# A change to a kernel

A Trainium2 kernel in Tile. Each change is traced through the code before it is run; then its result is given, and at the end why.

## The inputs

From the reference program:

~~~python
D_MODEL = 1024
BATCH = 1
SEQ = 1024
DEPTH = 1
GLA_HEADS = 4
GLA_DK = 64
GLA_DV = 128
GLA_KEY_W = GLA_HEADS * GLA_DK
GLA_VAL_W = GLA_HEADS * GLA_DV
GLA_GATE_RANK = 16
GLA_GATE_NORMALIZER = 16.0
GLA_CHUNK = 64
POOL_GROUPS = 4
POOL_WINDOWS = (2, 4, 8, 16)
POOL_W = D_MODEL // 2
POOL_GW = POOL_W // POOL_GROUPS
IN_WIDTHS = (GLA_KEY_W, GLA_KEY_W, GLA_VAL_W, GLA_VAL_W, GLA_GATE_RANK, POOL_W, D_MODEL, D_MODEL)
D_IN = sum(IN_WIDTHS)
N_GROUPS = 4
EXPERTS_PER_GROUP = 8
N_EXPERTS = N_GROUPS * EXPERTS_PER_GROUP
TOP_K_IN_GROUP = 2
D_EXPERT = 256
MOE_BLOCK = 128
NORM_EPS = 1e-6
MIX_WIDTH = D_MODEL
CONV_WIDTH = MIX_WIDTH // 2
ATTN_HEADS = 8
HEAD_DIM = (MIX_WIDTH - CONV_WIDTH) // ATTN_HEADS
ATTN_WIDTH = ATTN_HEADS * HEAD_DIM
CONV_K = 3
DILATED_CONFIGS = ((128, 1), (512, 4), (2048, 16))
Q_BLOCK = 128
NUM_BUCKETS = 32
MAX_DISTANCE = 1024
EPS = 1e-6
NEG = -1e30
_drawn_inputs = setup_inputs
def setup_inputs(seed=0):
    out = dict(first_inputs(seed))
    for name, value in second_inputs(seed + 1).items():
        if name != "x":
            out[name + "_2"] = value
    return out
def setup_inputs(seed=0):
    import zlib
    import numpy as np
    out = dict(_drawn_inputs(seed))
    spreads = {}
    factors = {'b_router_group': 7.763,
     'b_router_expert': 3.416,
     'conv_b_2': 8.0,
     'q_norm_w_2': 8.0,
     'k_norm_w_2': 8.0,
     'rel_bias_2': 3.091}
    for name, (base, spread) in spreads.items():
        noise = np.random.default_rng([zlib.crc32(name.encode()), seed]).standard_normal(out[name].shape)
        drawn = base * np.exp(spread * noise) if base else spread * noise
        out[name] = __import__('jax').numpy.asarray(drawn.astype(out[name].dtype))
    for name, factor in factors.items():
        out[name] = (out[name] * factor).astype(out[name].dtype)
    return out
~~~

## The kernel

This version passes the check below. Parts that the changes do not touch are left out, as marked.

~~~python
import heapq
import math
from contextlib import ExitStack
import numpy as np
import concourse.bass as bass
import concourse.tile as tile
from concourse import mybir
from concourse.masks import make_identity
from concourse._compat import with_exitstack
F32 = mybir.dt.float32
F32R = mybir.dt.float32r
BF16 = mybir.dt.bfloat16
I32 = mybir.dt.int32
AF = mybir.ActivationFunctionType
OP = mybir.AluOpType
AX = mybir.AxisListType
P = 128
T = 1024
D = 1024
NT = T // P
KC = D // P
EPS = 1e-6
BIG = 1e30
NE = 32
NOB = 21
CAP = 96
QD = 5
D1, D2, D3, D4, D5, D6 = 1, 2, 2, 1, 1, 1
LASTB = 5
NX = 1
AHEAD, FA, KEEP = 5, 3, 2
DILS = (1, 4, 16)
SKEW = 384
NBUCKET = 32
RSQRT_MAGIC = 0x5F3759DF
class Later:
    def __init__(self):
        self.now = 0
        self.n = 0
        self.queue = []
    def at(self, delay, fn):
        heapq.heappush(self.queue, (self.now + delay, self.n, fn))
        self.n += 1
    def step(self, n=1):
        for _ in range(n):
# ... lines 46 to 52 left out
def first_then_second_block(ctx: ExitStack, tc: tile.TileContext, a: dict, out: bass.AP):
    nc = tc.nc
    V, A, G, PE, SY = nc.vector, nc.scalar, nc.gpsimd, nc.tensor, nc.sync
    late = Later()
    C = ctx.enter_context(tc.tile_pool(name="const", bufs=1))
    S = ctx.enter_context(tc.tile_pool(name="small", bufs=2))
    B = ctx.enter_context(tc.tile_pool(name="blocks", bufs=1))
    PS = ctx.enter_context(tc.tile_pool(name="psum", bufs=8, space=bass.MemoryType.PSUM))
# ... lines 61 to 68 left out
    NBLK, NWR, NWH, NEW, NRB = 26, 4, 3, 0, 19
    def blk(name, shape=(P, 2, 512), dtype=F32):
        return B.tile(list(shape), dtype, name=name, tag="blk", bufs=NBLK)
    def psum(shape, name="ps"):
        t = PS.tile([P, 512], F32, name=name, tag="ps")
        n = int(np.prod(shape[1:]))
        v = t[: shape[0], :n]
        if len(shape) == 3:
            v = v.rearrange("p (a b) -> p a b", a=shape[1])
        elif len(shape) == 4:
            v = v.rearrange("p (a b c) -> p a b c", a=shape[1], b=shape[2])
        return v
    def rsqrt(x, n):
        y = S.tile([P, n], F32, name="rsq_y", tag=f"rsy{n}", bufs=6)
        u = S.tile([P, n], F32, name="rsq_u", tag=f"rsu{n}", bufs=3)
        V.tensor_scalar(y.bitcast(I32), x.bitcast(I32), 1, None, op0=OP.logical_shift_right)
        V.tensor_scalar(y.bitcast(I32), y.bitcast(I32), -1, RSQRT_MAGIC, op0=OP.mult, op1=OP.add)
        for _ in range(3):
            V.scalar_tensor_tensor(u, y, -0.5, y, op0=OP.mult, op1=OP.mult)
            V.tensor_mul(u, u, x)
            V.scalar_tensor_tensor(y, u, 1.5, y, op0=OP.add, op1=OP.mult)
        return y
    def mean_rstd(ss, n, width):
        V.tensor_scalar(ss, ss, 1.0 / width, EPS, op0=OP.mult, op1=OP.add)
        return rsqrt(ss, n)
    def raw_w(src, k, n, tag="wr"):
        raw = B.tile([P, k, n], F32, name="wr", tag=tag, bufs=NWR if tag == "wr" else NBLK)
# ... lines 96 to 102 left out
    def split(hi, lo, src, scale=None):
        if scale is None:
            both = A.copy(hi, src), V.tensor_sub(lo, src, hi.bitcast(F32))
        else:
            both = (A.activation(hi, src, AF.Copy, scale=scale),
                    V.scalar_tensor_tensor(lo, src, scale, hi.bitcast(F32), op0=OP.mult, op1=OP.subtract))
        return [i.ins for i in both]
    def split_w(src, k, n, tag="wr", keep=False):
        raw = raw_w(src, k, n, tag)
        hi, lo = split_tiles(k, n, keep)
# ... lines 113 to 118 left out
    def pair(w, c0, kc=KC, later=False):
        raws = [raw_w(w[k0 * P:(k0 + 4) * P, c0:c0 + 256].rearrange("(k p) n -> p k n", p=P), 4, 256)
                for k0 in range(0, kc, 4)]
        def make(m):
            if kc == 4:
                hl = B.tile([P, 2, 4, P], F32R, name="wb", tag="wb", bufs=4)
                hi, lo = hl[:, 0], hl[:, 1]
            else:
                hi, lo = split_tiles(kc, P)
# ... lines 128 to 132 left out
        PE.matmul(ps, lhs[0], rhs[0], start=start, stop=False)
        PE.matmul(ps, lhs[0], rhs[1], start=False, stop=False)
        PE.matmul(ps, lhs[1], rhs[0], start=False, stop=stop)
    def cols_first(w, xT, emit, kc=KC, blocks=None):
        ps = psum((P, 512))
# ... lines 138 to 146 left out
    def low_rank(xT, emit, blocks=None):
        ps = psum((P, 512))
        for k in range(2 if blocks else 0):
            blocks(k)
        for k in range(KC):
            if blocks and k + 2 < KC:
                blocks(k + 2)
            hi, lo = xT.parts[k][:, 0, :], xT.parts[k][:, 1, :]
# ... lines 155 to 180 left out
    halves = [slice(0, 512), slice(512, 1024)]
    class Acts:
        def __init__(self, label):
            self.parts = [blk(f"{label}{k}", dtype=F32R) for k in range(KC)]
            self.r = self.rb = None
# ... lines 186 to 200 left out
        def take(self, dst, ps, scale=1.0):
# ... lines 202 to 218 left out
    raws, n_raw, extra, loads = {}, [0], [], []
    w_experts = (a["w_exp_gate"][0], a["w_exp_up"][0], a["w_exp_down"][0])
    def load_expert(e, after=None):
# ... lines 222 to 228 left out
        for src in srcs:
# ... lines 230 to 233 left out
            raw = pool.tile([P, src.shape[1], src.shape[2]], F32, name="ew", tag=tag, bufs=bufs)
# ... lines 235 to 242 left out
    R = experts.enter_context(tc.tile_pool(name="routing", bufs=1))
    first = ExitStack()
    W = first.enter_context(tc.tile_pool(name="first", bufs=1))
    ident = C.tile([P, P], F32, name="ident")
# ... lines 247 to 259 left out
    def col_scales(cs):
        part = S.tile([P, 4, 4], F32, name="ss16", tag="ss16", bufs=2)
        for c, xc in enumerate(cs):
            sq = blk("sq", (P, 4, 256))
            for i in range(4):
                A.activation(sq[:, i], xc[:, i], AF.Square, accum_out=part[:, i, c:c + 1])
        ss = S.tile([P, 4], F32, name="ss4", tag="ss4", bufs=2)
        V.tensor_reduce(ss, part, axis=AX.X, op=OP.add)
# ... lines 268 to 276 left out
    def row_scales(xs):
        ss = S.tile([P, 4], F32, name="ss4", tag="ss4", bufs=2)
        for i, xt in enumerate(xs):
            sq = blk("sq", (P, D))
            A.activation(sq, xt, AF.Square, accum_out=ss[:, i:i + 1])
        return mean_rstd(ss, 4, D)
    def normed(xs):
        r = row_scales(xs)
        for i, xt in enumerate(xs):
            V.tensor_scalar(xt, xt, r[:, i:i + 1], None, op0=OP.mult)
        return xs
    def turned_rows(parts, n, name, queue):
# ... lines 289 to 297 left out
        def turn():
            ps = psum((P, n))
            PE.transpose(ps, gr, ident[:n, :n])
            t = C.tile([P, n], F32, name=name)
            V.tensor_copy(t, ps)
            return t
        return turn
# ... lines 305 to 307 left out
    def load_low():
        raw = W.tile([P, KC, 16], F32, name="w_low_raw")
        SY.dma_start(raw, w_in[:, 1536:1552].rearrange("(k p) n -> p k n", p=P))
        split(w_low[:, :, :16], w_low[:, :, 16:], raw)
# ... lines 312 to 317 left out
    G.memset(tri, 1.0)
    G.affine_select(out=tri, in_=tri, compare_op=OP.is_ge, fill=0.0, base=0, pattern=[[1, P]], channel_multiplier=-1)
    le_mask = W.tile([P, P], I32, name="le_mask")
    V.tensor_copy(le_mask, tri)
    before = C.tile([P, P], BF16, name="before")
    V.tensor_sub(before, tri, ident)
# ... lines 324 to 326 left out
    V.tensor_scalar(tri16[:, :P], tri, 1.0 / 16, None, op0=OP.mult)
    V.tensor_scalar(tri16[:64, :P], tri16[:64, :P], -1.0 / 16, None, op0=OP.add)
# ... lines 329 to 331 left out
    G.iota(iota_s, pattern=[[1, P]], base=0, channel_multiplier=0, allow_small_or_imprecise_dtypes=True)
    rank8 = C.tile([P, 8], F32, name="rank8")
    V.tensor_scalar(rank8, iota_s[:, :8], -1.0, 8.0, op0=OP.mult, op1=OP.add)
    pcol = C.tile([P, 1], F32, name="pcol")
    G.iota(pcol, pattern=[[1, 1]], base=0, channel_multiplier=1, allow_small_or_imprecise_dtypes=True)
    cnt = W.tile([P, 4, 16], F32, name="cnt")
    for g, wd in enumerate((2, 4, 8, 16)):
        V.tensor_scalar(cnt[:, g, :], iota_s[:, :16], 1.0, float(wd), op0=OP.add, op1=OP.min)
    V.reciprocal(cnt, cnt)
    wa = W.tile([P, 256], F32R, name="wa")
    def load_alpha():
        raw = blk("wa_raw", (P, 256))
        V.memset(raw[96:], 0.0)
        for c in range(0, 96, 16):
            SY.dma_start(raw[c:c + 16, :], a["w_alpha_up"].rearrange("o r n -> (o r) n"))
        for c in (96, 97):
            SY.dma_start(raw[c:c + 1, :], a["b_alpha"])
        def parts():
            low = blk("wa_low", (P, 256))
            V.tensor_copy(wa, raw)
            V.tensor_sub(low, raw, wa.bitcast(F32))
            V.tensor_copy(wa[64:96], low[64:96])
            V.tensor_scalar(wa[96:], raw[96:], ident[96:, 96:97], None, op0=OP.mult)
            V.scalar_tensor_tensor(wa[96:], low[96:], ident[96:, 97:98], wa[96:].bitcast(F32), op0=OP.mult, op1=OP.add)
        return parts
    split_alpha = load_alpha()
    wr = R.tile([P, KC, 72], F32R, name="w_router")
    fold = R.tile([72, 36], F32, name="fold")
    G.memset(fold, 0.0)
    for base in (0, -36):
        G.affine_select(out=fold, in_=fold, compare_op=OP.not_equal, fill=1.0, base=base, pattern=[[-1, 36]],
                        channel_multiplier=1)
    br = R.tile([P, 36], F32, name="b_router")
    g2 = R.tile([P, D], F32, name="g2")
# ... lines 366 to 376 stand in the diff
        SY.dma_start(br[:, 4:], a["b_router_expert"].rearrange("o g e -> o (g e)").to_broadcast([P, 32]))
    strip_d = tc.dram_tile([8, 3, SKEW], F32, name="strip")
    skew_d = tc.dram_tile([P, 8 * 3 * SKEW], F32, name="skew")
    rb = C.tile([NBUCKET + 1, 8], F32, name="rel_bias")
    def bias_strips():
        V.memset(rb, 1.0)
        SY.dma_start(rb[:NBUCKET, :], a["rel_bias_2"])
        V.tensor_scalar(rb[:NBUCKET, :], rb[:NBUCKET, :], -1.0, None, op0=OP.mult)
        pick = blk("pick", (NBUCKET + 1, 2, SKEW)), blk("pick", (NBUCKET + 1, 2, SKEW))
        SY.dma_start(pick[0], a["bucket_rows"][:, :2, :])
        SY.dma_start(pick[1][:, 0, :], a["bucket_rows"][:, 2, :])
        def strips():
            for c in range(3):
                ps = psum((8, SKEW))
                PE.matmul(ps, rb, pick[c // 2][:, c % 2, :], start=True, stop=True)
                st = blk("strip_sb", (8, SKEW))
                V.tensor_copy(st, ps)
                SY.dma_start(strip_d[:, c, :], st)
            SY.dma_start(skew_d, strip_d.rearrange("h c s -> (h c s)").rearrange("(o n) -> o n", o=1)
                         .to_broadcast([P, 8 * 3 * SKEW]))
        late.at(STRIPS, strips)
    x_acc = tc.dram_tile([T, D], F32, name="x_acc")
    h2_d = tc.dram_tile([T, D], F32, name="h2_rows")
    wgt = C.tile([P, 3, NT, 2], BF16, name="wgt")
    posk = C.tile([P, NT, 2], F32, name="posk")
    oh = C.tile([P, NT, 2, NE], BF16, name="oh")
    asg = C.tile([P, NT, NE], BF16, name="asg")
    row_idx = C.tile([P, NE], I32, name="row_idx")
    y_d = tc.dram_tile([2 * T, D], F32, name="y_rows")
    row_wgt = C.tile([P, NE], F32, name="row_wgt")
# ... lines 407 to 409 left out
    rows = [("norm_w", a["norm_w_2"].rearrange("(k p) -> k p", p=P)),
# ... lines 411 to 417 left out
    at = {}
    nrow = 0
    for name, src in rows:
        at[name] = nrow
        nrow += src.shape[0]
    turn_gains = turned_rows([src for _, src in rows], nrow, "gains", G)
    gains = []
    def gain(name, k, n=1):
        if not gains:
            gains.append(turn_gains())
        return gains[0][:, at[name] + k:at[name] + k + n]
    sT = [W.tile([P, 2, 2, P], F32, name=f"sT{i}") for i in range(2)]
    for t in sT:
        G.memset(t, 0.0)
    carry = W.tile([P, 2, P], F32, name="carry")
# ... lines 433 to 491 stand in the diff
        e = R.tile(shape, F32, name="fe", tag=f"fe{n}", bufs=2)
        top = R.tile([P, 4], F32, name="top", tag="top", bufs=4)
        V.tensor_reduce(top, x, axis=AX.X, op=OP.max)
        V.tensor_tensor(e, x, top[:, :, None].to_broadcast(shape), op=OP.is_equal)
        V.tensor_mul(e, e, rank8[:, None, :n].to_broadcast(shape))
        V.tensor_reduce(m, e, axis=AX.X, op=OP.max)
        V.tensor_tensor(onehot, e, m[:, :, None].to_broadcast(shape), op=OP.is_equal)
        return top
    def small(name, shape, dtype=F32):
        return R.tile([P] + list(shape), dtype, name=name, tag=name, bufs=1)
    def route_half(hf):
        ts = slice(4 * hf, 4 * hf + 4)
        lg = lgs[hf]
        gl = lg[:, :, :4]
        ohg = small("ohg", (4, 4))
        gm = first_max(gl, 4, ohg)
        eg = small("eg", (4, 4))
        V.tensor_sub(eg, gl, gm[:, :, None].to_broadcast([P, 4, 4]))
        A.activation(eg, eg, AF.Exp)
        gp = small("gp", (4,))
        V.tensor_reduce(gp, eg, axis=AX.X, op=OP.add)
        V.reciprocal(gp, gp)
        le = small("le", (4, 4, 8))
        V.tensor_mul(le, lg[:, :, 4:].rearrange("p t (g e) -> p t g e", g=4),
                     ohg[:, :, :, None].to_broadcast([P, 4, 4, 8]))
        el = small("el", (4, 8))
        V.tensor_reduce(el, le.rearrange("p t g e -> p t e g"), axis=AX.X, op=OP.add)
        o1, o2 = small("o1", (4, 8)), small("o2", (4, 8))
        e1 = first_max(el, 8, o1)
        V.scalar_tensor_tensor(el, o1, -BIG, el, op0=OP.mult, op1=OP.add)
        e2 = first_max(el, 8, o2)
        for k, o in enumerate((o1, o2)):
            V.tensor_mul(oh[:, ts, k, :].rearrange("p t (g e) -> p t g e", g=4),
                         ohg[:, :, :, None].to_broadcast([P, 4, 4, 8]),
                         o[:, :, None, :].to_broadcast([P, 4, 4, 8]))
        V.tensor_add(asg[:, ts, :], oh[:, ts, 0, :], oh[:, ts, 1, :])
        val = blk("val", (P, 4, 2, 6, NE), BF16)
        A.activation(val[:, :, :, 0, :], oh[:, ts], AF.Copy, scale=pcol)
# ... lines 530 to 536 stand in the diff
        pp = psum((P, 4, NE))
        for i in range(4):
            t = 4 * hf + i
            for tt in range(t):
                PE.matmul(pp[:, i, :], onesb, asg[:, tt, :], start=tt == 0, stop=False)
            PE.matmul(pp[:, i, :], before, asg[:, t, :], start=t == 0, stop=True)
        ex = small("ex", (4,))
        V.tensor_sub(ex, e2, e1)
        A.activation(ex, ex, AF.Exp)
        pr = small("pr", (4, 2, NE))
        V.tensor_mul(pr, oh[:, ts], pp[:, :, None, :].to_broadcast([P, 4, 2, NE]))
        V.tensor_reduce(posk[:, ts, :], pr, axis=AX.X, op=OP.add)
        sels = []
        for i in range(2):
            sel = R.tile([P, 4, P], BF16, name="sel", tag="sel", bufs=2)
# ... lines 552 to 554 left out
            sels.append(sel)
        den = small("den", (4,))
        V.tensor_scalar(den, ex, 1.0, None, op0=OP.add)
        V.reciprocal(den, den)
        w2 = small("w2", (4, 2))
        V.tensor_mul(w2[:, :, 0], gp, den)
        V.tensor_mul(w2[:, :, 1], w2[:, :, 0], ex)
        rest = small("rest", (4, 2))
        V.tensor_copy(wgt[:, 0, ts, :], w2)
# ... lines 564 to 594 stand in the diff
        V.memset(aT[96:].bitcast(F32), 1.0)
        def parts_of(low):
            V.tensor_copy(aT[:32], low[:32])
            V.tensor_sub(aT[32:64], low[:32], aT[:32].bitcast(F32))
            V.tensor_copy(aT[64:96], aT[:32].bitcast(F32))
        def emit_a(ps):
            def scaled():
                h.owe(r0[0])
                low = W.tile([P, 512], F32, name="low", tag="tmp", bufs=4)
                V.tensor_mul(low[:32, :], ps[:32, :], h.rb[:32, :])
                parts_of(low)
            if hf == 0:
                late.at(2 * OWE, scaled)
            else:
                parts_of(ps)
        def turn(k):
            ins = h.block(turn_part, gain1[:, k:k + 1], k)
            if k <= LASTB:
                newest[:] = ins
        low_rank(h, emit_a, None if hf else turn)
# ... lines 615 to 619 left out
        if hf == 1:
            zero = blk("zero", (P, D))
            G.memset(zero, 0.0)
            for i in range(8):
                r0_ = T * (i // 4) + P * (i % 4)
                late.at(2 * i, lambda r0_=r0_: SY.dma_start(y_d[r0_:r0_ + P], zero))
        if hf == 0:
            split_alpha()
            r0.append(col_scales(xc0))
            pw_raw = raw_w(a["pool_w"].rearrange("o g c d -> c (o g) d"), 4, P)
            split(pw[:, 0], pw[:, 1], pw_raw)
        la = blk("la", (P, 4, 256))
        def decay_logs():
            ea = blk("ea", (P, 4, 256))
            for c in (0, 2):
                ps = psum((P, 2, 256))
                for i in range(2):
                    PE.matmul(ps[:, i, :], aT[:, (c + i) * P:(c + i + 1) * P], wa, start=True, stop=True)
                V.tensor_scalar(la[:, c:c + 2, :], ps, 0.0, None, op0=OP.min)
                A.activation(ea[:, c:c + 2, :], ps, AF.Abs)
            A.activation(ea, ea, AF.Exp, scale=-1.0)
            A.activation(ea, ea, AF.Ln, bias=ones, scale=1.0)
            V.tensor_sub(la, la, ea)
        late.at(1 if hf else 2 * OWE, decay_logs)
        qT, kT = blk("qT"), blk("kT")
        for j in range(4):
            def emit_qk(ps, j=j):
                dst, scale = (qT[:, j, :], 0.125) if j < 2 else (kT[:, j - 2, :], 1.0)
                if h.rb is None and hf == 0:
                    late.at(2 * OWE - 2 - 2 * j, lambda: h.take(dst, ps, scale))
                else:
                    h.take(dst, ps, scale)
# ... lines 652 to 659 left out
        def decays():
            for c in range(4):
                ps = psum((P, 2, P + 1))
                for hp in range(2):
                    PE.matmul(ps[:, hp, :], la[:, c, hp * P:(hp + 1) * P], tri16, start=True, stop=True)
                V.tensor_copy(bmid[:, c, :], ps[:, :, P])
                V.tensor_copy(bend[:, c, :], ps[:, :, P - 1])
                for dst, src, sc in ((qd, qT, 1.0), (kd, kT, -1.0)):
                    A.activation(dst[:, c], ps[:, :, :P], AF.Exp, scale=sc)
# ... lines 669 to 675 left out
        late.at(4, decays)
# ... lines 677 to 680 left out
        def scores(c):
            ps = [psum((P, 2, P)) for _ in range(2)]
# ... lines 683 to 694 left out
        def outputs(c):
# ... lines 696 to 721 left out
            sq = W.tile([P, 4, P], F32, name="osq", tag="tmp", bufs=4)
            V.tensor_mul(sq, ov, ov)
            ss = W.tile([P, 4], F32, name="oss", tag="oss", bufs=2)
# ... lines 725 to 728 left out
        def pool(g, w):
# ... lines 730 to 736 left out
            while step < wd:
# ... lines 738 to 741 left out
            V.scalar_tensor_tensor(df, src[:, 16:], 1.0 / wd, up[:, 16:], op0=OP.mult, op1=OP.subtract)
# ... lines 743 to 746 left out
            split(dhl[:, 0, :], dhl[:, 1, :], df)
            mx = blk(f"mix{g}", dtype=F32R)
            mix.append(mx)
            def mixed():
                ps = psum((P, 512))
                mm3(ps, (pw[:, 0, g, :], pw[:, 1, g, :]), (dhl[:, 0, :], dhl[:, 1, :]), True, True)
                split(mx[:, 0, :], mx[:, 1, :], ps, gain("pool_s", g))
            late.at(3, mixed)
# ... lines 755 to 771 left out
        for c in range(4):
            fillers.pop(0)()
# ... lines 774 to 779 left out
        def gated(j):
            pt = psum((P, 512))
            for i in range(4):
                PE.transpose(pt[:, i * P:(i + 1) * P], on[i // 2][:, i % 2, j * P:(j + 1) * P], ident)
            t = W.tile([P, 512], F32, name="ogt", tag="tmp", bufs=4)
            V.scalar_tensor_tensor(t, pt, gain("gla_g", j), rsil[j // 2][:, j % 2, :], op0=OP.mult, op1=OP.mult)
            split(og[j][:, 0, :], og[j][:, 1, :], t)
        for j in range(4):
            late.at(1, lambda j=j: gated(j))
# ... lines 789 to 791 left out
        for jj in range(4):
# ... lines 793 to 795 left out
            for m in range(2):
                j = 2 * jj + m
                sg = [W.tile([P, 512], F32, name="sg", tag="tmp", bufs=4) for _ in range(2)]
# ... lines 799 to 803 left out
                split(mT[j][:, 0, :], mT[j][:, 1, :], sg[0])
        x1 = load_x(hf)
        if hf == 0:
            xn1 = normed(load_x(1))
            hT[1] = Acts("h1_")
            for k in range(KC):
                late.at(7 + k, lambda k=k: hT[1].block(xn1, gain1[:, k:k + 1], k))
        if hf == 1:
            first.close()
            extra.append(experts.enter_context(tc.tile_pool(name="extra", bufs=1)))
            return last_rows(mT, x1)
        for q in range(2):
            def emit(ps, i):
                dst = x1[i][:, halves[q]]
                V.tensor_add(dst, dst, ps)
# ... lines 819 to 824 stand in the diff
        for k0 in range(0, KC, 2):
            for i in range(4):
                sl = slice(i * P, (i + 1) * P)
                for k in (k0, k0 + 1):
                    mm3(tiles[i], (mT[k][:, 0, sl], mT[k][:, 1, sl]), w(k), k == 0, k == KC - 1)
            late.step(2)
        for i in range(4):
            dst = x1[i][:, halves[0]]
            V.tensor_add(dst, dst, tiles[i])
        w = wide(w_out, 512, keep=KEEP)
        for i in range(4):
            sl = slice(i * P, (i + 1) * P)
            ps = psum((P, 512))
            for k in range(KC):
                mm3(ps, (mT[k][:, 0, sl], mT[k][:, 1, sl]), w(k), k == 0, k == KC - 1)
                if k == KC // 2 - 1:
# ... lines 841 to 850 stand in the diff
    half(1)
# ... lines 852 to 864 stand in the diff
                                    bounds_check=T - 1, oob_is_err=False).ins
    def put_rows(src, place, n):
        G.indirect_dma_start(out=y_d, out_offset=bass.IndirectOffsetOnAxis(ap=place[:n], axis=0),
                             in_=src[:n], in_offset=None, bounds_check=2 * T - 1, oob_is_err=False)
    xT, gu, act, aT, yp = {}, {}, {}, {}, {}
    def fetch(e):
        return gather_rows(xg[e % (FA + 1)], row_idx[:, e:e + 1], CAP)
    def turn_rows(e):
        xv = xg[e % (FA + 1)].rearrange("p (c k) -> p k c", k=KC)
        hi, lo = [E.tile([P, KC, CAP], F32R, name="xh", tag="xh", bufs=4) for _ in range(2)]
        for q in range(2):
            ps = psum((P, 4, CAP))
            for i in range(4):
                PE.transpose(ps[:, i, :], xv[:CAP, 4 * q + i, :], ident[:CAP, :CAP])
            split(hi[:, 4 * q:4 * q + 4, :], lo[:, 4 * q:4 * q + 4, :], ps)
        xT[e] = hi, lo
    n_split = [0]
    def expert_tiles(k, n):
# ... lines 883 to 885 left out
        return [E.tile([P, k, n], F32R, name="ehl", tag="ehl", bufs=2 * NX) for _ in range(2)]
    def into(e, i):
# ... lines 888 to 890 left out
        for q in range(2):
            hi, lo = expert_tiles(4, 256)
            split(hi, lo, raws[e][2 * i + q])
            for kk in range(4):
                k = 4 * q + kk
                mm3(gu[e][:, i, :], (xh[:, k, :], xl[:, k, :]), (hi[:, kk, :], lo[:, kk, :]), k == 0, k == KC - 1)
        if i == 0:
            act[e] = E.tile([P, 256], F32, name="act", tag="act", bufs=2)
# ... lines 899 to 901 left out
    def turn_act(e):
        av = act[e].rearrange("p (c k) -> p k c", k=2)
        ps = psum((P, 2, CAP))
        for k in range(2):
            PE.transpose(ps[:, k, :], av[:CAP, k, :], ident[:CAP, :CAP])
        aT[e] = [E.tile([P, 2, CAP], F32R, name="ah", tag="ah", bufs=4) for _ in range(2)]
        split(aT[e][0], aT[e][1], ps)
    def down(e):
        ah, al = aT[e]
        yps = [psum((CAP, 512)) for _ in range(2)]
        for k in range(2):
            hi, lo = expert_tiles(2, 512)
            split(hi, lo, raws[e][4 + k])
            for n in range(2):
                mm3(yps[n], (ah[:, k, :], al[:, k, :]), (hi[:, n, :], lo[:, n, :]), k == 0, k == 1)
        yt = blk("yt", (P, D))
        for n in range(2):
            A.activation(yt[:CAP, halves[n]], yps[n], AF.Copy, scale=row_wgt[:CAP, e:e + 1])
        if e < NE - 1:
            put_rows(yt, row_place[:, e:e + 1], CAP)
        else:
            yhl = [blk("yhl", (P, D), F32R) for _ in range(2)]
            for n in range(2):
                split(yhl[0][:CAP, halves[n]], yhl[1][:CAP, halves[n]], yt[:CAP, halves[n]])
            last_y.extend([yt] + yhl)
    last_y = []
    last_place = E.tile([P, 1], I32, name="last_place")
    picks = []
    def place_last():
        at = E.tile([P, 5], F32, name="last_at")
        picks.append(blk("picks", (P, 512), F32R))
        V.tensor_copy(last_place, row_place[:, NE - 1:NE])
        V.tensor_copy(at[:, 4:], row_idx[:, NE - 1:NE])
        for i in range(4):
            V.tensor_scalar(at[:, i:i + 1], at[:, 4:], float(-P * i), None, op0=OP.add)
            V.tensor_scalar(picks[0][:, i * P:(i + 1) * P], iota_s, at[:, i:i + 1], None, op0=OP.is_equal)
    def add_last(c):
        for y in yc2[c]:
            V.tensor_add(xc2[c], xc2[c], y)
        for j in range(2):
            ps = psum((P, 2, 256))
            for i in range(2):
                b = 2 * j + i
                for part in range(2):
                    PE.matmul(ps[:, i, :], picks[0][:CAP, b * P:(b + 1) * P], last_y[1 + part][:CAP, 256 * c:256 * c + 256],
# ... lines 947 to 952 stand in the diff
    cnt_e = E.tile([P, NE], F32, name="cnt_e")
    more = E.tile([P, NE], F32, name="more")
    scan = [E.tile([P, NE], F32, name=f"scan{i}") for i in range(2)]
    n_more = E.tile([P, 1], I32, name="n_more")
    number = E.tile([P, 1], F32, name="number")
    def count_more():
        cp = psum((P, NE))
        for t in range(NT):
            PE.matmul(cp, onesb, asg[:, t, :], start=t == 0, stop=t == NT - 1)
        V.tensor_copy(cnt_e, cp)
        V.tensor_scalar(more, cnt_e, float(CAP), None, op0=OP.is_gt)
        for j in range(1, T // P):
            V.scalar_tensor_tensor(more, cnt_e, float(CAP + P * j), more, op0=OP.is_gt, op1=OP.add)
        V.tensor_copy(scan[0], more)
        step, cur = 1, 0
        while step < NE:
            V.tensor_copy(scan[1 - cur][:, :step], scan[cur][:, :step])
            V.tensor_add(scan[1 - cur][:, step:], scan[cur][:, step:], scan[cur][:, :NE - step])
            step, cur = 2 * step, 1 - cur
        V.tensor_copy(n_more, scan[cur][:, NE - 1:NE])
        V.memset(number, 0.0)
        return scan[cur]
    for e in range(NE):
        if e + FA < NE:
            fetch(e + FA)
        if e + AHEAD < NE:
# ... lines 979 to 981 left out
        if e == NE - 4:
            place_last()
        into(e, 0)
        if e + 1 < NE:
# ... lines 986 to 991 left out
    turn_act(NE - 1)
    down(NE - 1)
    xc2, turn_part2 = load_cols(x_acc, "x2c")
    end_reg = nc.values_load(n_more[0:1, 0:1], min_val=0, max_val=NOB)
    with tc.For_i(0, end_reg, 1):
        mine = E.tile([P, NE], F32, name="mine")
        left = E.tile([P, NE], F32, name="left")
        V.tensor_scalar(left, ends, number, None, op0=OP.is_gt)
        V.tensor_sub(mine, ends, more)
        V.tensor_scalar(mine, mine, number, None, op0=OP.is_le)
        V.tensor_mul(mine, mine, left)
        part = E.tile([P, 2], F32, name="part")
        V.tensor_mul(left, mine, iota_e)
        V.tensor_reduce(part[:, 0:1], left, axis=AX.X, op=OP.add)
        V.tensor_sub(left, more, ends)
        V.tensor_scalar(left, left, number, None, op0=OP.add)
        V.tensor_mul(left, left, mine)
        V.tensor_reduce(part[:, 1:2], left, axis=AX.X, op=OP.add)
        which = E.tile([P, 1], I32, name="which")
        V.tensor_copy(which, part[:, 0:1])
        begin = E.tile([P, 1], F32, name="begin")
        V.tensor_scalar(begin, part[:, 1:2], float(P), float(CAP), op0=OP.mult, op1=OP.add)
        e_reg = nc.values_load(which[0:1, 0:1], engines=[mybir.EngineType.SP], min_val=0, max_val=NE - 1)
        pos = E.tile([P, NT, 2], F32, name="pos")
        V.tensor_scalar(pos, posk, begin, None, op0=OP.subtract)
        hit = blk("hit", (P, NT * 2, NE))
        V.tensor_mul(hit, oh.rearrange("p t k e -> p (t k) e"), mine[:, None, :].to_broadcast([P, NT * 2, NE]))
        mark = E.tile([P, NT, 2], F32, name="mark")
        V.tensor_reduce(mark.rearrange("p t k -> p (t k)"), hit, axis=AX.X, op=OP.add)
        rv = E.tile([P, NT, 2, 6], BF16, name="rv")
        V.tensor_scalar(rv[:, :, :, 0], mark, pcol, None, op0=OP.mult)
# ... lines 1023 to 1031 stand in the diff
                sel = E.tile([P, P], BF16, name="lsel", tag="lsel", bufs=2)
                V.tensor_scalar(sel, iota_s, pos[:, t, k:k + 1], None, op0=OP.is_equal)
                PE.matmul(sp, sel, rv[:, t, k, :], start=t == 0 and k == 0, stop=t == NT - 1 and k == 1)
# ... lines 1035 to 1041 stand in the diff
        for q in range(2):
            ps = psum((P, 4, P))
            for i in range(4):
                PE.transpose(ps[:, i, :], xv[:, 4 * q + i, :], ident)
            A.copy(lx[:, 4 * q:4 * q + 4, :], ps)
        lgu = psum((P, 2, 256))
        for i, w in enumerate((wg, wu)):
            src = w[bass.ds(e_reg, 1)].rearrange("o (p k) n -> p (o k) n", p=P)
            for q in range(2):
                wt = blk("lwt", (P, 4, 256))
                SY.dma_start(wt, src[:, 4 * q:4 * q + 4, :])
                for kk in range(4):
                    k = 4 * q + kk
                    PE.matmul(lgu[:, i, :], lx[:, k, :], wt[:, kk, :], start=k == 0, stop=k == KC - 1)
        lact = E.tile([P, 256], F32, name="act", tag="act", bufs=2)
# ... lines 1057 to 1059 left out
        ps = psum((P, 2, P))
        for k in range(2):
            PE.transpose(ps[:, k, :], av[:, k, :], ident)
        laT = E.tile([P, 2, P], F32, name="laT")
        A.copy(laT, ps)
        src = wd[bass.ds(e_reg, 1)].rearrange("o (p k) n -> p (o k) n", p=P)
        lyp = [psum((P, 512)) for _ in range(2)]
        for k in range(2):
            wt = blk("lwt", (P, 1, 1024))
            SY.dma_start(wt, src[:, k:k + 1, :])
            for n in range(2):
                PE.matmul(lyp[n], laT[:, k, :], wt[:, 0, halves[n]], start=k == 0, stop=k == 1)
        lyt = blk("lyt", (P, D))
        for n in range(2):
            A.activation(lyt[:, halves[n]], lyp[n], AF.Copy, scale=lw)
        put_rows(lyt, lp, P)
        V.tensor_scalar(number, number, 1.0, None, op0=OP.add)
    yc2 = []
    for c in range(4):
        yc2.append([])
        for k in range(2):
            yt = blk("y2c", (P, 4, 256))
            SY.dma_start(yt, y_d[T * k:T * k + 512, 256 * c:256 * c + 256].rearrange("(i p) n -> p i n", p=P))
            yc2[c].append(yt)
    put_rows(last_y[0], last_place, CAP)
    experts.close()
    xb_d = tc.dram_tile([T, D], F32, name="xb_rows")
    att = ExitStack()
    W = att.enter_context(tc.tile_pool(name="attn", bufs=1))
    def load_x2():
        xs = []
        for t in range(4, NT):
            xt = blk(f"x2_{t}", (P, D))
            SY.dma_start(xt, x_acc[t * P:(t + 1) * P])
            for k in range(2):
                yt = blk("y2", (P, D))
                SY.dma_start(yt, y_d[T * k + t * P:T * k + (t + 1) * P])
                V.tensor_add(xt, xt, yt)
            xs.append(xt)
        return xs
    def both_scales(ss):
        r1 = mean_rstd(ss[:, 0, :], 4, D)
        V.tensor_mul(ss[:, 1, :], ss[:, 1, :], r1)
        V.tensor_mul(ss[:, 1, :], ss[:, 1, :], r1)
        r2 = mean_rstd(ss[:, 1, :], 4, D)
        V.tensor_mul(r2, r2, r1)
        return r1, r2
    def second_scales(xs):
        ss = S.tile([P, 2, 4], F32, name="ss24", tag="ss24", bufs=2)
        us = []
        for i, xt in enumerate(xs):
            sq = blk("sq", (P, D))
            A.activation(sq, xt, AF.Square, accum_out=ss[:, 0, i:i + 1])
            u = blk("u2", (P, D))
            V.tensor_mul(u, xt, gf)
            A.activation(sq, u, AF.Square, accum_out=ss[:, 1, i:i + 1])
            us.append(u)
        r1, r2 = both_scales(ss)
        for i, (xt, u) in enumerate(zip(xs, us)):
            t = 4 + i
            V.tensor_scalar(xt, u, r2[:, i:i + 1], None, op0=OP.mult)
            V.tensor_scalar(u, u, r1[:, i:i + 1], None, op0=OP.mult)
            G.dma_start(xb_d[t * P:(t + 1) * P], u)
    def second_cols(cs):
        part = S.tile([P, 2, 4, 4], F32, name="ss32", tag="ss32", bufs=1)
        us = []
        for c, xc in enumerate(cs):
            sq, u = blk("sq", (P, 4, 256)), blk("u2", (P, 4, 256))
            V.tensor_mul(u, xc, gf[:, None, 256 * c:256 * c + 256].to_broadcast([P, 4, 256]))
            for i in range(4):
                A.activation(sq[:, i], xc[:, i], AF.Square, accum_out=part[:, 0, i, c:c + 1])
                A.activation(sq[:, i], u[:, i], AF.Square, accum_out=part[:, 1, i, c:c + 1])
            us.append(u)
        ss = S.tile([P, 2, 4], F32, name="ss24", tag="ss24", bufs=2)
        V.tensor_reduce(ss, part, axis=AX.X, op=OP.add)
# ... lines 1135 to 1154 left out
    def conv(hf, cc):
# ... lines 1156 to 1169 left out
        def up(m):
            us[m] = W.tile([P, 512], F32, name="cu", tag="tmp", bufs=NTMP)
            first = (hf, cc, m) == (0, 0, 0)
            turn = turn2 if first else None
# ... lines 1174 to 1227 left out
    def queries_keys(hf):
        for iqk, (dst, c0) in enumerate(((qT, 2048), (kT, 2560))):
            pair_rows = []
            def emit(ps, i, dst=dst, iqk=iqk, pair_rows=pair_rows):
# ... lines 1232 to 1238 left out
                ss = W.tile([P, 8], F32, name="qss", tag="qss", bufs=2)
# ... lines 1240 to 1247 left out
                if i % 2:
                    two = pair_rows[-2:]
                    def turn(j):
                        pt = psum((P, 2, 2, P))
                        for b in range(2):
                            for x in range(2):
                                hp = 2 * j + x
                                PE.transpose(pt[:, x, b, :], two[b][:, hp * P:(hp + 1) * P], ident)
                        for x in range(2):
                            A.activation(dst[2 * j + x][:, (t - 1) * P:(t + 1) * P].rearrange("p (i q) -> p i q", i=2),
                                         pt[:, x], AF.Copy, scale=qg[:, iqk:iqk + 1])
# ... lines 1259 to 1300 left out
    def load_values(hp, cfg, pr):
        c0 = hp * P
        v = hd[hp]["v"][cfg, pr] = W.tile([P, 3, P], F32, name="vt", tag="vt", bufs=4)
        if cfg == 0:
            lo, hi = 256 * pr - 64, 256 * pr + 320
# ... lines 1306 to 1339 left out
    def powers(hp, cfg, pr):
# ... lines 1341 to 1343 left out
        sp = [psum((P, 2, 256)) for _ in range(2)]
# ... lines 1345 to 1468 left out
    def turn_weights(n, kp):
        raw = w2[n, kp]
# ... lines 1471 to 1474 left out
        tag, bufs = ("wr", NWR) if spare else ("blk", NBLK)
# ... lines 1476 to 1492 left out
        ps = psum((P, 512))
# ... lines 1494 to 1567 left out
def host_consts():
    rows = np.zeros((NBUCKET + 1, 3, SKEW), np.float32)
# ... lines 1570 to 1599 left out
~~~

## The check

Each version is built for the chip and then run in the instruction-level simulator with its race detector on. The run must end, and the outputs must be finite and agree with the reference within bounds. A version can fail by a data race, a semaphore race, a deadlock, NaN or inf, wrong values, a read of memory that it has not written, or a refusal by the build. The simulator fills memory that was never written with NaN and refuses most reads of bytes that still belong to an earlier tile. Tile gives a tile its slot at its first write; tiles of one tag take their slots in the order in which the code first writes them, while other ready work may be reordered; a deadlock over slots is found when the kernel is built.

## Change 1, to the kernel above

~~~diff
--- before.py
+++ after.py
@@ -366,11 +366,11 @@
     def load_router():
         SY.dma_start(g2, a["norm2_g"].to_broadcast([P, D]))
         raw = blk("wr_raw", (P, KC, 36))
-        SY.dma_start(raw[:, :, :4], a["w_router_group"].rearrange("o (p k) g -> (o p) k g", p=P))
+        SY.dma_start(raw[:, :, :4], a["w_router_group"].rearrange("o (k p) g -> p (o k) g", p=P))
         for g in range(4):
-            SY.dma_start(raw[:, :, 4 + 8 * g:12 + 8 * g], a["w_router_expert"][0, g].rearrange("(p k) e -> p k e", p=P))
+            SY.dma_start(raw[:, :, 4 + 8 * g:12 + 8 * g], a["w_router_expert"][0, g].rearrange("(k p) e -> p k e", p=P))
         g2k = R.tile([P, KC], F32, name="g2k")
-        SY.dma_start(g2k, a["norm2_g"].rearrange("o (p k) -> (o p) k", p=P))
+        SY.dma_start(g2k, a["norm2_g"].rearrange("o (k p) -> p (o k)", p=P))
         V.tensor_mul(raw, raw, g2k[:, :, None].to_broadcast([P, KC, 36]))
         split(wr[:, :, :36], wr[:, :, 36:], raw)
         SY.dma_start(br[:, :4], a["b_router_group"].to_broadcast([P, 4]))
@@ -433,59 +433,81 @@
     tails = W.tile([P, 4, 16], F32, name="tails")
     V.memset(tails, 0.0)
     pw = W.tile([P, 2, 4, P], F32R, name="pw")
-    slot_ps = []
+    sums = []
     r0 = []
     lgs = {}
-    turned, unscaled = set(), []
+    class Rows:
+        def __init__(self, t, x1):
+            self.t, self.x1 = t, x1
+            self.ss = S.tile([P, 2], F32, name="ss1", tag="ss1", bufs=4)
+            self.hi, self.lo = [blk("x1T", (P, KC, P), F32R) for _ in range(2)]
+            if t % 4 == 0:
+                lgs[t // 4] = small("lg", (4, 36))
+        def squares(self, q):
+            sq = blk("sq", (P, 512))
+            A.activation(sq, self.x1[:, halves[q]], AF.Square, accum_out=self.ss[:, q:q + 1])
+            if q == 0:
+                V.tensor_scalar(self.ss[:, :1], self.ss[:, :1], 1.0 / D, EPS, op0=OP.mult, op1=OP.add)
+        def scale(self):
+            V.scalar_tensor_tensor(self.ss[:, 1:], self.ss[:, 1:], 1.0 / D, self.ss[:, :1], op0=OP.mult, op1=OP.add)
+            self.r = rsqrt(self.ss[:, 1:], 1)
+        def turn(self, q):
+            ps = psum((P, 4, P))
+            for k in range(4 * q, 4 * q + 4):
+                PE.transpose(ps[:, k % 4, :], self.x1[:, k * P:(k + 1) * P], ident)
+            split(self.hi[:, 4 * q:4 * q + 4, :], self.lo[:, 4 * q:4 * q + 4, :], ps)
+        def gained(self, q):
+            if q == 0:
+                self.h2 = blk("h2", (P, D))
+            V.tensor_mul(self.h2[:, halves[q]], self.x1[:, halves[q]], g2[:, halves[q]])
+        def scaled(self):
+            t = self.t
+            if t == NT - 1:
+                A.activation(self.h2, self.h2, AF.Copy, scale=self.r)
+            else:
+                self.h2 = blk("h2", (P, D))
+                V.scalar_tensor_tensor(self.h2, self.x1, self.r, g2, op0=OP.mult, op1=OP.mult)
+            G.dma_start(h2_d[t * P:(t + 1) * P], self.h2)
+        def logits(self):
+            t = self.t
+            ps = psum((72, P))
+            for k in range(KC):
+                PE.matmul(ps, wr[:, k, :], self.hi[:, k, :], start=k == 0, stop=k == KC - 1)
+                if k + 1 < KC:
+                    PE.matmul(ps[:36], wr[:, k, :36], self.lo[:, k, :], start=False, stop=False)
+                if k + 2 == KC:
+                    PE.matmul(ps[:36], wr[:, k + 1, :36], self.lo[:, k + 1, :], start=False, stop=False)
+            lt = R.tile([72, P], F32, name="lgT", tag="lgT", bufs=2)
+            V.tensor_copy(lt, ps)
+            if t >= NT - 2:
+                self.scaled()
+            late.at(D3 if t < 4 else D6, lambda: self.folded(lt))
+        def folded(self, lt):
+            t = self.t
+            lp = psum((P, 36))
+            PE.matmul(lp, lt, fold, start=True, stop=True)
+            V.scalar_tensor_tensor(lgs[t // 4][:, t % 4, :], lp, self.r, br, op0=OP.mult, op1=OP.add)
+            if t % 4 == 3:
+                route_half(t // 4)
+            if t < NT - 2:
+                self.scaled()
     def route_rows(t, x1):
-        ss = S.tile([P, 1], F32, name="ss1", tag="ss1", bufs=4)
-        sq = blk("sq", (P, D))
-        A.activation(sq, x1, AF.Square, accum_out=ss)
-        r = mean_rstd(ss, 1, D)
-        if t < NT - 1:
-            G.dma_start(x_acc[t * P:(t + 1) * P], x1)
-        xv = x1.rearrange("p (c k) -> p k c", k=KC)
-        hi, lo = [blk("x1T", (P, KC, P), F32R) for _ in range(2)]
-        if t % 4 == 0:
-            lgs[t // 4] = small("lg", (4, 36))
+        rows = Rows(t, x1)
+        for q in range(2):
+            rows.squares(q)
+        rows.scale()
+        G.dma_start(x_acc[t * P:(t + 1) * P], x1)
         def turn():
             for q in range(2):
-                ps = psum((P, 4, P))
-                for i in range(4):
-                    PE.transpose(ps[:, i, :], xv[:, 4 * q + i, :], ident)
-                split(hi[:, 4 * q:4 * q + 4, :], lo[:, 4 * q:4 * q + 4, :], ps)
-            late.at(D2 if t < 4 else D5, logits)
-            turned.add(t)
-            while unscaled:
-                unscaled.pop()()
-        def logits():
-            ps = psum((72, P))
-            for k in range(KC):
-                PE.matmul(ps, wr[:, k, :], hi[:, k, :], start=k == 0, stop=k == KC - 1)
-                if k + 1 < KC:
-                    PE.matmul(ps[:36], wr[:, k, :36], lo[:, k, :], start=False, stop=False)
-                if k + 2 == KC:
-                    PE.matmul(ps[:36], wr[:, k + 1, :36], lo[:, k + 1, :], start=False, stop=False)
-            lt = R.tile([72, P], F32, name="lgT", tag="lgT", bufs=2)
-            V.tensor_copy(lt, ps)
-            late.at(D3 if t < 4 else D6, lambda: folded(lt))
-        def folded(lt):
-            lp = psum((P, 36))
-            PE.matmul(lp, lt, fold, start=True, stop=True)
-            V.scalar_tensor_tensor(lgs[t // 4][:, t % 4, :], lp, r, br, op0=OP.mult, op1=OP.add)
-            if t % 4 == 3:
-                route_half(t // 4)
-            def scaled_rows():
-                h2 = blk("h2", (P, D))
-                V.scalar_tensor_tensor(h2, x1, r, g2, op0=OP.mult, op1=OP.mult)
-                G.dma_start(h2_d[t * P:(t + 1) * P], h2)
-                if t == NT - 1:
-                    G.dma_start(x_acc[t * P:(t + 1) * P], x1)
-            if t == NT - 2 and NT - 1 not in turned:
-                unscaled.append(scaled_rows)
-            else:
-                scaled_rows()
+                rows.turn(q)
+            late.at(D2 if t < 4 else D5, rows.logits)
         late.at(D1 if t < 4 else D4, turn)
+    def route_last_rows(rows):
+        rows.squares(1)
+        rows.gained(1)
+        rows.turn(1)
+        rows.scale()
+        rows.logits()
     def first_max(x, n, onehot):
         shape = [P, 4, n]
         m = R.tile([P, 4], F32, name="fm", tag="fm", bufs=2)
@@ -530,7 +552,7 @@
         for i in range(4):
             A.activation(val[:, i, :, 1, :], oh[:, 4 * hf + i], AF.Copy, scale=float(4 * hf + i + 1))
         for k in range(2):
-            A.activation(val[:, :, k, 5, :], oh[:, ts, k, :], AF.Copy, scale=float(k))
+            A.activation(val[:, :, k, 2, :], oh[:, ts, k, :], AF.Copy, scale=float(k))
         late.at(1 if hf else PLACES, lambda: places(hf, val, gp, e1, e2))
     def places(hf, val, gp, e1, e2):
         ts = slice(4 * hf, 4 * hf + 4)
@@ -564,31 +586,40 @@
         V.tensor_sub(rest, w2, wgt[:, 0, ts, :])
         V.tensor_copy(wgt[:, 1, ts, :], rest)
         V.tensor_sub(wgt[:, 2, ts, :], rest, wgt[:, 1, ts, :])
-        V.tensor_mul(val.rearrange("p t k v e -> p (t k) v e")[:, :, 2:5, :],
+        V.tensor_mul(val.rearrange("p t k v e -> p (t k) v e")[:, :, 3:, :],
                      oh[:, ts].rearrange("p t k e -> p (t k) e")[:, :, None, :].to_broadcast([P, 8, 3, NE]),
                      wgt[:, :, ts, :].rearrange("p j t k -> p (t k) j")[:, :, :, None].to_broadcast([P, 8, 3, NE]))
         late.at(1 if hf else PLACES, lambda: slots(hf, val, sels))
     def slots(hf, val, sels):
-        if hf == 0:
-            slot_ps.append(psum((P, 6, NE)))
-        for i in range(4):
-            t = 4 * hf + i
-            for k in range(2):
-                PE.matmul(slot_ps[0].rearrange("p a b -> p (a b)"), sels[i // 2][:, 2 * (i % 2) + k, :],
-                          val[:, i, k].rearrange("p a b -> p (a b)"),
-                          start=t == 0 and k == 0, stop=t == NT - 1 and k == 1)
-    def row_tables(idx, place, w, ps, n, pool):
+        for v0 in (0, 3):
+            ps = psum((P, 3, NE))
+            for i in range(4):
+                for k in range(2):
+                    PE.matmul(ps.rearrange("p a b -> p (a b)"), sels[i // 2][:, 2 * (i % 2) + k, :],
+                              val[:, i, k, v0:v0 + 3].rearrange("p a b -> p (a b)"),
+                              start=i == 0 and k == 0, stop=i == 3 and k == 1)
+            if hf == 0:
+                sums.append(R.tile([P, 3, NE], F32, name=f"sums{v0}"))
+                V.tensor_copy(sums[-1], ps)
+            else:
+                sv = sums[v0 // 3]
+                V.tensor_add(sv, sv, ps)
+                if v0 == 0:
+                    sums.append(extra[0].tile([P, NE], I32, name="row_place"))
+                    row_places(row_idx, sums[2], sv, NE, R)
+                else:
+                    row_weights(row_wgt, sv[:, 0, :], sv[:, 1, :], sv[:, 2, :])
+    def row_places(idx, place, sv, n, pool):
         f = pool.tile([P, n], F32, name="ri_f", tag=f"rif{n}", bufs=1)
         e = pool.tile([P, n], F32, name="ri_e", tag=f"rie{n}", bufs=1)
-        sv = pool.tile([P, 6, n], F32, name="ri_s", tag=f"ris{n}", bufs=1)
-        V.tensor_copy(sv, ps)
         V.tensor_scalar(e, sv[:, 1, :], 0.0, float((1 << 20) + P), op0=OP.is_equal, op1=OP.mult)
         V.scalar_tensor_tensor(f, sv[:, 1, :], float(P), sv[:, 0, :], op0=OP.mult, op1=OP.add)
         V.scalar_tensor_tensor(idx, f, -float(P), e, op0=OP.add, op1=OP.add)
-        V.scalar_tensor_tensor(f, sv[:, 5, :], float(T), f, op0=OP.mult, op1=OP.add)
+        V.scalar_tensor_tensor(f, sv[:, 2, :], float(T), f, op0=OP.mult, op1=OP.add)
         V.scalar_tensor_tensor(place, f, -float(P), e, op0=OP.add, op1=OP.add)
-        V.tensor_add(e, sv[:, 2, :], sv[:, 3, :])
-        V.tensor_add(w, e, sv[:, 4, :])
+    def row_weights(w, a, b, c):
+        V.tensor_add(w, a, b)
+        V.tensor_add(w, w, c)
     def half(hf):
         h = hT[hf]
         aT = W.tile([P, 512], F32R, name="aT", tag="aT", bufs=1)
@@ -819,6 +850,11 @@
                 if q == 1:
                     late.at(2 * i, lambda: route_rows(4 * hf + i, x1[i]))
             rows_first(wide(w_out, 512 * q), mT, emit)
+    xg, final = [], []
+    def clear_rows(n):
+        for _ in range(n):
+            xg.append(blk("xg", (P, D)))
+            G.memset(xg[-1], 0.0)
     def last_rows(mT, x1):
         w = wide(w_out, 0)
         tiles = [psum((P, 512)) for _ in range(4)]
@@ -841,10 +877,18 @@
                     late.step()
             dst = x1[i][:, halves[1]]
             V.tensor_add(dst, dst, ps)
-            route_rows(4 + i, x1[i])
+            if i < 3:
+                route_rows(4 + i, x1[i])
+            else:
+                route_last_rows(final[0])
             if i == 0:
                 for e in range(2):
                     load_expert(e)
+            if i == 1:
+                final.append(Rows(NT - 1, x1[3]))
+                final[0].squares(0)
+                final[0].gained(0)
+                late.at(1, lambda: final[0].turn(0))
             late.step()
     half(0)
     bias_strips()
@@ -852,13 +896,10 @@
     load_expert(2)
     load_expert(3)
     late.flush()
-    row_place = extra[0].tile([P, NE], I32, name="row_place")
-    row_tables(row_idx, row_place, row_wgt, slot_ps[0], NE, R)
     wg, wu, wd = w_experts
     E = extra[0]
-    xg = [blk(f"xg{i}", (P, D)) for i in range(FA + 1)]
-    for t in xg:
-        G.memset(t, 0.0)
+    row_place = sums[2]
+    clear_rows(FA + 1 - len(xg))
     def gather_rows(dst, idx, n):
         return G.indirect_dma_start(out=dst[:n], out_offset=None, in_=h2_d,
                                     in_offset=bass.IndirectOffsetOnAxis(ap=idx[:n], axis=0),
@@ -947,6 +988,7 @@
                               start=part == 0, stop=part == 1)
             V.tensor_add(xc2[c][:, 2 * j:2 * j + 2, :], xc2[c][:, 2 * j:2 * j + 2, :], ps)
     fetched = [fetch(e) for e in range(FA)]
+    G.dma_start(x_acc[(NT - 1) * P:], final[0].x1)
     load_expert(4, after=fetched[0])
     turn_rows(0)
     iota_e = iota_s[:, :NE]
@@ -1023,9 +1065,9 @@
         for t in range(NT):
             V.tensor_scalar(rv[:, t, :, 1], mark[:, t, :], float(t + 1), None, op0=OP.mult)
         for j in range(3):
-            V.tensor_mul(rv[:, :, :, 2 + j], mark, wgt[:, j])
+            V.tensor_mul(rv[:, :, :, 3 + j], mark, wgt[:, j])
         for k in range(2):
-            V.tensor_scalar(rv[:, :, k, 5], mark[:, :, k], float(k), None, op0=OP.mult)
+            V.tensor_scalar(rv[:, :, k, 2], mark[:, :, k], float(k), None, op0=OP.mult)
         sp = psum((P, 6))
         for t in range(NT):
             for k in range(2):
@@ -1035,7 +1077,10 @@
         li = E.tile([P, 1], I32, name="li")
         lw = E.tile([P, 1], F32, name="lw")
         lp = E.tile([P, 1], I32, name="lp")
-        row_tables(li, lp, lw, sp.rearrange("p (a b) -> p a b", b=1), 1, E)
+        sv = E.tile([P, 6, 1], F32, name="lsv")
+        V.tensor_copy(sv[:, :, 0], sp)
+        row_places(li, lp, sv, 1, E)
+        row_weights(lw, sv[:, 3, :], sv[:, 4, :], sv[:, 5, :])
         gather_rows(xg[0], li, P)
         xv = xg[0].rearrange("p (c k) -> p k c", k=KC)
         lx = blk("lx", (P, KC, P))
~~~

### Trace

**Step 1. Inventory.**
- Router hunk: the DMA views of `w_router_group`, `w_router_expert` and `norm2_g` go from `(p k)` to `(k p)`. It touches `raw`, `g2k` and `wr`.
- Routing hunk: `slot_ps`, `turned` and `unscaled` go, and `sums` and class `Rows` come. `ss1` grows to [P,2], `sq` becomes [P,512], and `route_last_rows` is new.
- `val` hunks: k moves from column 5 to 2, and the weights move from 2:5 to 3:6.
- `slots`: two PSUM groups of [P,3,32] per half, summed in SBUF. `row_tables` splits into `row_places` and `row_weights`.
- `last_rows`: block 7 is started at i == 1 and finished at i == 3.
- After the flush: `row_place = sums[2]`, and `clear_rows` makes `xg`. The x_acc store of block 7 moves behind the first three fetches.
- Loop hunk: `rv` columns are renumbered, and `lsv` is copied from `sp`.

**Step 2. Does the contraction still pair equal features?** `raw[p,k]` now holds row 128k+p, and `g2k[p,k]` holds gain 128k+p. `turn` transposes `self.x1[:, k * P:(k + 1) * P]` into `ps[:, k % 4, :]`, so partition p of chunk k is feature 128k+p. For k=0, 5 and 7 the chunks start at 0, 640 and 896 on both sides. The experts keep `"p (c k) -> p k c"` on gathered natural-order rows with their own weights, which did not move. The pairing holds.

**Step 3. Is the g2k load legal?** Its last dimension now steps 128 elements. The Trainium skill, in "DMA: Bandwidth & Descriptors", says such a dimension costs one descriptor per element. That gives 1024 descriptors over 16 engines, 64 each, far below 65,535. Whether the builder wants a permission for it is not visible in lines 61 to 68. A small doubt remains.

**Step 4. The statistic.** `squares(0)` writes ss[:,0], which then becomes ss0/1024+EPS. `squares(1)` writes ss[:,1]. `scale` forms ss1/1024 + ss[:,0], which is the mean plus EPS. `rsqrt` reads column 1 at n=1. For block 7, `squares(0)` runs at i == 1, after the printed loop that adds `tiles[i]` into `halves[0]` of all four x1. That half is final. `squares(1)` runs after `V.tensor_add(dst, dst, ps)` of i == 3. Both columns are written before `scale`.

**Step 5. Block 7's rows.** `gained(0)` allocates h2 and fills columns 0..511, and `gained(1)` fills 512..1023. `scaled` multiplies by r in place, giving x1·g2·r. Block 6 calls `scaled` in `logits`, and blocks 0 to 5 call it in `folded`. The tests `t >= NT - 2` and `t < NT - 2` are complementary, so each h2_d block is stored once. `self.r` exists in each case because `scale()` is traced earlier.

**Step 6. Can route_half(1) run before block 6 is folded?** Let route_rows(6) end at time c.
- `turn` is due at c+1, which is the step that ends i=2.
- `logits(6)` is due at c+2, the middle step of i=3, and it schedules folded(6) for c+3.
- `route_last_rows` then calls `logits(7)` at now=c+2, scheduling folded(7) for c+3 with a larger n.
- The closing step pops (c+3, smaller n) first.

So folded(6) precedes folded(7), and all four slices of lgs[1] are written before `route_half(1)`. The margin is one sequence number, but the heap key settles it. turn(0) of block 7 is due one step after i == 1, well before `logits(7)`.

**Step 7. Small rings.** `lgT` has two slots. lt5 is folded at the end step of i=2, before lt7 is written. `ss1` has four slots, and block 7 holds one across block 6 only. `rsy1` has six, with at most about three live. No new `lg` tile is asked for, since 7 % 4 is not 0.

**Step 8. The slot sums.** In half 0 each v0 runs eight matmuls, start at i=0,k=0 and stop at i=3,k=1, over 96 columns (384 bytes of a bank). Each group has its own PSUM tile, so neither start flag clears the other's bits. The copy gives sums[0] and sums[1]. In half 1, v0=0 uses sums[0] and appends row_place as sums[2]. v0=3 uses `sums[3 // 3]`, which is sums[1]. `extra[0]` exists because it is appended before `last_rows`. A slot is hit by one assignment in one half, so the F32 add is value plus zero.

**Step 9. Column numbers.** `val` 0 is p, 1 is t+1, 2 is k, and 3..5 are the weight parts. All six are written before `slots`. `row_places` reads 0, 1, 2, and `row_weights` gets sv 0, 1, 2 of the second group. In the loop, `rv` 0, 1, 2, 3..5 match `sv[:, 3]` to `sv[:, 5]`. `V.tensor_copy(sv[:, :, 0], sp)` is [P,6] on both sides. Space: two tiles of 384 bytes replace `ris32` of 768 bytes.

**Step 10. x_acc and xg.** `G.dma_start(x_acc[(NT - 1) * P:], final[0].x1)` precedes `load_cols(x_acc, ...)` in the trace, and the DRAM tile's dependence orders it with a wait before a later read of the same rows. x1[3] is not written after i == 3, and its slot is kept until that store. `clear_rows(FA + 1 - len(xg))` is clear_rows(4), so each xg row is zero before the first gather into it may skip it.

**Step 11. Do the early tiles of block 7 starve tag "blk"?** During i=3 the live ones are mT 8, x1 about 2 to 3, the split weights that `keep=KEEP` puts there (6), x1T of block 6 (2), x1T of block 7 (2), h2 of block 7 (1) and a passing sq or h2 or two, so about 23. Experts 0 and 1 add up to 12 raws, but the pool choice stands in lines 222 to 233, which are left out. `NRB` = 19 and the other ring sizes suggest a mix. If more than a few of the 12 sat in "blk", the 26 would be exceeded and a later first write there could wait for a slot, at worst in a deadlock. The printed lines do not show this. After the flush, holding x1[3] adds one slot, while xg needs four and the store depends only on finished data. It lies ahead of `load_expert(4)` in the code.

**Step 12. Neighbours and operands.** `A.activation(self.h2, self.h2, AF.Copy, scale=self.r)` takes a [P,1] SBUF scalar, which ScalarE allows. GpSimd touches no PSUM. The new vector operations read at most one PSUM tensor each.

**Step 13. Weighing.** No printed line yields a fault. The riskiest new access is the half-wise handling of block 7 next to block 6's delayed fold, closed by the heap key in `heapq.heappush(self.queue, (self.now + delay, self.n, fn))`. The remaining doubts are slot pressure on "blk" (a deadlock) and the strided g2k load (a refusal). The forecast is a pass.

Verdict before the run: it passes the check (chance of passing: 77 in 100).

### Result

The version passed the check.

## Why change 1 passed

A near version produced NaN or inf:

~~~text
NonfiniteError: x_acc_164 has 131072 nan elements, 100%
~~~

From that version to this one:

~~~diff
--- before.py
+++ after.py
@@ -851,5 +851,5 @@
                     late.at(2 * i, lambda: route_rows(4 * hf + i, x1[i]))
             rows_first(wide(w_out, 512 * q), mT, emit)
-    xg = []
+    xg, final = [], []
     def clear_rows(n):
         for _ in range(n):
@@ -857,5 +857,4 @@
             G.memset(xg[-1], 0.0)
     def last_rows(mT, x1):
-        final = []
         w = wide(w_out, 0)
         tiles = [psum((P, 512)) for _ in range(4)]
@@ -990,4 +989,5 @@
             V.tensor_add(xc2[c][:, 2 * j:2 * j + 2, :], xc2[c][:, 2 * j:2 * j + 2, :], ps)
     fetched = [fetch(e) for e in range(FA)]
+    G.dma_start(x_acc[(NT - 1) * P:], final[0].x1)
     load_expert(4, after=fetched[0])
     turn_rows(0)
~~~

The place most easily lost is the `x_acc` store of the last row block. The old `folded` wrote it under `if t == NT - 1:`. Now block 7 goes through `route_last_rows`, which stores nothing to `x_acc`, and `route_rows`, which does store, is called in `last_rows` only under `if i < 3:`. The line that keeps the tensor whole is `G.dma_start(x_acc[(NT - 1) * P:], final[0].x1)`, after the first fetches. It can name the tile because `final` is created beside `xg` instead of inside `last_rows`.

The near version kept `final = []` inside `last_rows` and had no such store. Rows 896 to 1023 of `x_acc` were then never written. The later read `SY.dma_start(xt, x_acc[t * P:(t + 1) * P])` in `load_x2`, at t = 7, takes 128 x 1024 = 131072 elements, which is the count in the message, all NaN. The message names the tensor but no instruction, so this reader is the likely one; the body of `load_cols` is left out.

The deciding rule comes from the stated check: memory never written holds NaN. In the passing version the store is written ahead of both `load_cols(x_acc, "x2c")` and `load_x2`, and Tile orders the store and a later read of the same rows by dependence. `x1[3]` has its last write before the store.

On a chip. No chip run of this version is shown, and a pass in the simulator leaves that open.

The trace in hindsight. The forecast was right. Step 10 decided it: it quotes the moved store, places it ahead of one read of `x_acc` and finds `x1[3]` unchanged after i == 3. It names `load_cols`, while the likely reader of rows 896 to 1023 is `load_x2`, which comes later still, so the order holds. Step 13 ranks the fold of block 6 as riskiest instead; the near run points to the store.

Step 6 recounts: folded(6) and folded(7) share c+3, and the sequence number orders them, though the body of `step` is left out. Step 11 rested on left-out pool choices and an estimated slot count. The pass settles its deadlock doubt, and step 3's doubt about a build refusal.

To carry over. When a special path replaces the general routine for the last block, list every DRAM store of the old path and find each one in the new path, ahead of the first read of those rows.
